# Two-layer trunk of convolution, masked attention and gated feed-forward

A Trainium2 kernel in raw Bass, and a series of changes to it. Each change is traced through the code, then its result is given.

Each of the `DEPTH` = 2 layers runs input projections, a 31-tap depthwise convolution, attention over 64 steps, an output projection and a gated feed-forward, with activations held channel-major in SBUF. PE forms each dense product from high and low halves in `split_product`, alternating between the two-bank PSUM tensors `mm[0]` and `mm[1]` for all but the down projection, while `stat_b` and `stat_s` take that one, transposes, channel sums and attention outputs. ACT makes the high halves, squares and copies out of PSUM; DVE makes the low halves, runs taps and adds results into `x`; Pool adds squares and takes inverse roots. Each engine has its own program, and counting semaphores are the only order between engines. Most waits name a running count through `at(l, per_layer, base, ...)`, so each increment must occur exactly as often as the layer totals say.

## The inputs

The reference program's inputs, by name, type and shape:

~~~text
x: float32 [1, 1024, 1024]
positions: int32 [1, 1024]
mix_norm_gain: float32 [2, 1024]
w_in: float32 [2, 1024, 2560]
q_norm_gain: float32 [2, 64]
k_norm_gain: float32 [2, 64]
conv_dw_kernel: float32 [2, 31, 512]
conv_dw_bias: float32 [2, 512]
conv_ln_gain: float32 [2, 512]
conv_ln_bias: float32 [2, 512]
w_out: float32 [2, 1024, 1024]
ffn_norm_gain: float32 [2, 1024]
w_up: float32 [2, 1024, 5632]
ffn_dw_kernel: float32 [2, 3, 5632]
ffn_dw_bias: float32 [2, 5632]
w_down: float32 [2, 2816, 1024]
~~~

## The kernel

This version passes the check below. Parts that the changes do not touch are left out, as marked.

~~~python
from contextlib import ExitStack
import numpy as np
import concourse.bass as bass
import concourse.mybir as mybir
F32 = mybir.dt.float32
F32R = mybir.dt.float32r
I32 = mybir.dt.int32
ALU = mybir.AluOpType
ACT = mybir.ActivationFunctionType
AX = mybir.AxisListType
P = 128
D_MODEL = 1024
SEQ = 1024
DEPTH = 2
HEADS = 8
HEAD_DIM = 64
ATTN = HEADS * HEAD_DIM
CONV_CH = D_MODEL - ATTN
TAPS = 31
PATTERNS = ((128, 1), (512, 4), (2048, 16))
ROPE_THETA = 10000.0
D_FF = 2816
FFN_TAPS = 3
EPS = 1e-6
NEG = -1e30
SCALE = HEAD_DIM ** -0.5
KT = D_MODEL // P
TB = SEQ // P
BANK = 512
CT = CONV_CH // P
PAIRS = HEADS // 2
HALF = HEAD_DIM // 2
HPT = P // HALF
QKG = 2 * HEADS // HPT
FT = D_FF // P
GROUPS = FT // 2
U_CONV, U_QK, U_V = 0, 2, 2 * CT + 2 * QKG
U_OUT = U_V + PAIRS
U_FFN = U_OUT + KT
UNITS = U_FFN + 3 * FT
M_PROJ, M_SCORE = 0, U_OUT
M_OUT = M_SCORE + HEADS * TB
M_UP = M_OUT + 2 * KT
MM = M_UP + 2 * FT
STAT_B = 2 + QKG + 2
SMALL = 2 + QKG + 1
B_QK, B_MEAN, B_LN, B_NORM2 = 1, 1 + QKG, 2 + QKG, 3 + QKG
S_QK, S_LN, S_NORM2 = 1, 1 + QKG, 2 + QKG
SQ_ADDS = KT // 2 - 1
QK_STORES = 16 * 4 * HPT * QKG
STEPS = HEADS * TB
O_AT = 22
BLOCKS = (0, 7, 1, 6, 2, 5, 3, 4)
DOWN = GROUPS * KT
X_UPD = 2 * KT + DOWN
C_PAR = TAPS + 3
F_PAR = FFN_TAPS + 1
assert CT == QKG
TAPS_OWN, TAPS_NEXT, TAPS_LATE, TAPS_ATTN = range(1, 9), range(9, 18), range(18, 20), range(20, TAPS)
TAPS_AT = (1, 0, 1, 0, 1, 1, 1, 1)
# ... lines 61 to 73 left out
FILLS = turn_schedule()
PT = len(FILLS)
assert PT % 2 == 0
LAST_FILL = [max(i for i, f in enumerate(FILLS) if f[1] == "p" and f[2] == n) for n in range(STEPS)]
# ... lines 78 to 85 left out
def trunk(nc, xT, positions, weights, gains, qk_gains, conv_par, ffn_par, inv_freq, mask, outT):
    ctx = ExitStack()
    with ctx:
        def sb(name, shape, dt=F32, to=ctx):
            return to.enter_context(nc.sbuf_tensor(name, shape, dt))
        def sem(name):
            return ctx.enter_context(nc.semaphore(name))
# ... lines 93 to 156 left out
        mm = [ctx.enter_context(nc.psum_tensor(f"mm{i}", [P, 2 * BANK], F32)) for i in range(2)]
        aux = [ctx.enter_context(nc.psum_tensor(f"aux{i}", [P, 2 * BANK], F32)) for i in range(2)]
        stat_b, stat_s = aux
        o_nat = rinv[:].rearrange("p (b c) -> p b c", b=TB)
        qk_scratch = nc.dram_tensor("qk_scratch", (2 * HEADS, 2, 2, HALF, SEQ), F32, kind="Internal").ap()
# ... lines 162 to 203 left out
        N_PARAMS = 4
        quarter = SEQ // HPT
        def at(l, per_layer, base, step=0, i=0):
            return l * per_layer + i * step + base
        def up_unit(g, n):
            return n if g == 0 else 6 * g - 2 + n
        def down_unit(g):
            return 8 + 6 * g if g < GROUPS - 1 else 3 * FT - 2
        def raw_count(l, base, step=0, i=0):
            return (l * (UNITS // 2) + i * (step // 2) + (base // 2 + 1)) * 16
        def plain(eng):
            eng.sem_inc(waits_passed, 1)
        block = ctx.enter_context(nc.Block())
        @block.sync
        def _(sp):
# ... lines 219 to 228 left out
            for dst, src in ((qkg, qk_gains), (cpar, conv_par), (fpar, ffn_par), (logcount, mask)):
                sp.dma_start(dst[:], src).then_inc(params_loaded, 16)
            for l in range(DEPTH):
                def load(slot, base, step=0, i=0):
                    sp.wait_ge(weights_split, at(l, UNITS, base + 1, step, i))
                    sp.dma_start(w_raw[slot][:], weights[l, i * step + base]).then_inc(raw_loaded[slot], 16)
                def load_pair(base, step=0, i=0):
                    load(0, base, step, i)
                    load(1, base + 1, step, i)
# ... lines 238 to 244 left out
                def load_head(b, h):
                    def rows(which, *part):
                        src = qk_scratch[(which * HEADS + h,) + part]
                        return src.rearrange("n d s -> (n d) s" if part else "a n d s -> (a n d) s")
# ... lines 249 to 264 left out
                load(0, 22)
                sp.wait_ge(mm_full, at(l, MM, U_OUT))
                load_head(1, 1)
                plain(sp)
                load(1, 23)
                for h in range(2, HEADS):
                    sp.wait_ge(mm_full, at(l, MM, M_SCORE + (h - 1) * TB))
                    load_head(h % 2, h)
                with sp.Fori(0, (UNITS - 24) // 2) as n:
# ... lines 274 to 279 left out
        def _(pe):
            pe.wait_ge(consts_ready, 3)
            plain(pe)
            def split_product(acc, w, operand, start, stop):
                wh, wl = w
                xh, xl = operand
                last = None
                for n, (a, b) in enumerate(((wh, xh), (wh, xl), (wl, xh))):
                    for half in range(2):
                        cols = slice(half * BANK, (half + 1) * BANK)
                        last = pe.matmul(acc[:, cols], a, b[:, cols], start=start and n == 0, stop=stop and n == 2)
                return last
            for l in range(DEPTH):
                def unit(slot, buf, ubase, mbase, ustep=0, mstep=0, i=0, norm=None, midway=None):
                    pe.wait_ge(weights_split, at(l, UNITS, ubase + 3, ustep, i))
                    pe.wait_ge(mm_read, at(l, MM, mbase + 1, mstep, i))
                    for k in range(KT):
                        cols = slice(k * P, (k + 1) * P)
                        if norm is not None:
                            pe.wait_ge(x_split, at(l, 2 * KT, norm * KT + k + 1))
                        if midway and k == KT // 2:
                            midway()
                        last = split_product(mm[buf], (w_hi[slot][:, cols], w_lo[slot][:, cols]),
                                             (x_hi[:, k, :], x_lo[:, k, :]), k == 0, k == KT - 1)
                    last.then_inc(mm_full, 1)
                def sums(sources, rhs, n, s0, step=0, i=0):
                    pe.wait_ge(small_read, at(l, SMALL, s0 + 1, step, i))
                    for b in range(TB):
                        for src in sources:
                            last = pe.matmul(stat_s[:, b * n:(b + 1) * n], src[:, b * P:(b + 1) * P], rhs,
                                             start=src is sources[0], stop=src is sources[-1])
                    last.then_inc(small_full, 1)
                def spread(wide, s0, b0, step=0, i=0):
                    pe.wait_ge(widened, at(l, SMALL, s0 + 1, step, i))
                    pe.wait_ge(statb_read, at(l, STAT_B, b0 + 1, step, i))
                    for b in range(TB):
                        last = pe.transpose(stat_b[:, b * P:(b + 1) * P], wide[:, b * P:(b + 1) * P], ident[:])
                    last.then_inc(statb_full, 1)
                def norm_sums(squares, norm, s0):
                    pe.wait_ge(sq_added, at(l, 2 * SQ_ADDS, (norm + 1) * SQ_ADDS))
                    pe.wait_ge(sq_added2, at(l, 2, norm + 1))
                    sums((squares[0], squares[KT // 2]), ones[:, 0:1], 1, s0)
                def first_units():
                    lead = 4 if l else 2
                    order = [(0, k) for k in range(lead)] + [(1, k) for k in range(lead)]
                    order += [(u, k) for k in range(lead, KT) for u in range(2)]
                    for u, k in order:
                        if k == 0:
                            pe.wait_ge(weights_split, at(l, UNITS, u + 3))
                            pe.wait_ge(mm_read, at(l, MM, u + 1))
                        if u == 0:
                            pe.wait_ge(x_split, at(l, 2 * KT, k + 1))
                            if k == (KT - 2 if l else KT - 1):
                                pe.wait_ge(down_read, at(l, DOWN, 2))
                                norm_sums(squares1, 0, 0)
                        cols = slice(k * P, (k + 1) * P)
                        last = split_product(mm[u], (w_hi[u][:, cols], w_lo[u][:, cols]),
                                             (x_hi[:, k, :], x_lo[:, k, :]), k == 0, k == KT - 1)
                        if k == KT - 1:
                            last.then_inc(mm_full, 1)
                def rope_tables():
                    pe.wait_ge(rope_sin, 2)
                    pe.wait_ge(statb_read, 2)
                    pe.wait_ge(small_read, 2)
                    for acc, src in ((stat_b, rope_s), (stat_s, rope_c)):
                        for c in range(HPT):
                            last = pe.matmul(acc[:, c * quarter:(c + 1) * quarter], rope_pattern[:, c * P:(c + 1) * P], src,
                                             start=True, stop=True)
                    last.then_inc(rope_full, 1)
                first_units()
                spread(sb_, 0, 0)
# ... lines 351 to 368 left out
                def turn_v(t):
                    pe.wait_ge(v_ready, at(l, PAIRS, t + 1))
                    if t == 0:
                        pe.wait_ge(small_read, at(l, SMALL, S_LN + 1))
                    else:
                        pe.wait_ge(v_turned, at(l, PAIRS, t))
                    src = v_raw[t]
                    for b in range(TB):
                        last = pe.transpose(stat_s[:, b * P:(b + 1) * P], src[:, b * P:(b + 1) * P], ident[:])
                    last.then_inc(v_turn_full, 1)
                turn_v(0)
                unit(0, 0, U_V + 2, U_V + 2)
# ... lines 381 to 383 left out
                def scores(n):
                    h, qb = n // TB, BLOCKS[n % TB]
                    b = h % 2
                    if n % TB == 0:
                        pe.wait_ge(head_loaded[b], at(l, 80 * HEADS // 2, 80 * (h // 2 + 1)))
                    pe.wait_ge(mm_read, at(l, MM, M_SCORE + n + 1))
                    keys = (qb // 2 + 1) * 2 * P
                    for a in range(0, keys, BANK):
                        z = min(a + BANK, keys)
                        for k in (k_hh, k_ll):
                            last = pe.matmul(mm[n % 2][:, a:z], q_st[b][:, qb * P:(qb + 1) * P], k[b][:, a:z],
                                             start=k is k_hh, stop=k is k_ll)
                    last.then_inc(mm_full, 1)
                def turn(f):
                    n, kind, which, a, z = FILLS[f]
                    bank = stat_b[:, f % 2 * BANK:(f % 2 + 1) * BANK]
                    pe.wait_ge(pt_read[f % 2], at(l, PT // 2, f // 2 + 1))
                    if kind == "p":
                        if which == 0:
                            pe.wait_ge(statb_read, at(l, STAT_B, B_MEAN + 1))
                        pe.wait_ge(exp_done, at(l, STEPS, which + 1))
                        blocks = [sc[which % 3][:, kb * P:(kb + 1) * P] for kb in range(a, z)]
                    else:
                        pe.wait_ge(o_read, at(l, HEADS, 2 * which + 4))
                        blocks = [o_nat[:, qb, :] for qb in range(a * 4, a * 4 + 4)]
                    for c, block_ in enumerate(blocks):
                        last = pe.transpose(bank[:, c * P:(c + 1) * P], block_, ident[:])
                    last.then_inc(pt_full, 1)
                def attend(n):
                    h, qb = n // TB, BLOCKS[n % TB]
                    b, hh = h // 2, h % 2
                    if n == 0:
                        pe.wait_ge(v_turned, at(l, PAIRS, PAIRS))
                    if n % TB == 0:
                        pe.wait_ge(o_read, at(l, HEADS, h + 1))
                    for bank in range(2):
                        fills = [f for f in range(LAST_FILL[n] + 1) if f % 2 == bank]
                        pe.wait_ge(pt_read[bank], at(l, PT // 2, len(fills) + 1))
                    out = stat_s[:, hh * BANK + qb * HEAD_DIM:hh * BANK + (qb + 1) * HEAD_DIM]
                    for kb in range(qb + 1):
                        last = pe.matmul(out, pT[n % 2][:, kb, :], vp[b][:, kb, hh * HEAD_DIM:(hh + 1) * HEAD_DIM],
                                         start=kb == 0, stop=kb == qb)
                    last.then_inc(step_done, 1)
                for n in range(STEPS + 9):
                    if n < STEPS:
                        scores(n)
                    if n == 0:
                        turn_v(3)
                        plain(pe)
                    for f in range(PT):
                        if FILLS[f][0] == n and FILLS[f][1] == "p":
                            turn(f)
                    if 3 <= n < STEPS + 3:
                        attend(n - 3)
                    for f in range(PT):
                        if FILLS[f][0] == n and FILLS[f][1] == "o":
                            turn(f)
                def out_unit(u, k0, midway=None):
                    pe.wait_ge(weights_split, at(l, UNITS, U_OUT + u + 3))
                    for b in range(2):
                        if midway and b:
                            midway()
                        pe.wait_ge(mm_read, at(l, MM, M_OUT + 2 * u + b + 1))
                        for k in range(4):
                            cols = slice((b * 4 + k) * P, (b * 4 + k + 1) * P)
                            last = split_product(mm[b], (w_hi[u % 2][:, cols], w_lo[u % 2][:, cols]),
                                                 (x_hi[:, k0 + k, :], x_lo[:, k0 + k, :]), k == 0, k == 3)
                        last.then_inc(mm_full, 1)
                pe.wait_ge(conv_y, at(l, CT, CT))
                pe.wait_ge(y_summed, at(l, CT - 2, CT - 2))
                for half in range(2):
                    cols = slice(half * BANK, (half + 1) * BANK)
                    pe.wait_ge(pt_read[half], at(l, PT // 2, PT // 2 + 1))
                    for src in (y_sum, y[:, CT - 1, :]):
                        last = pe.matmul(stat_b[:, cols], ones[:], src[:, cols], start=src is y_sum,
                                         stop=src is not y_sum)
                last.then_inc(statb_full, 1)
                pe.wait_ge(o_split, at(l, 2 * PAIRS, 2 * PAIRS))
                out_unit(0, 0)
                def ln_sums():
                    pe.wait_ge(ln_added, at(l, CT - 1, CT - 1))
                    pe.wait_ge(o_read, at(l, HEADS, HEADS + 2))
                    sums((tg[:],), ones[:, 0:1], 1, S_LN)
                out_unit(1, 0, midway=ln_sums)
                out_unit(2, 0, midway=lambda: spread(sb_, S_LN, B_LN))
                out_unit(3, 0)
                pe.wait_ge(mix_conv, at(l, CT, CT))
                for u in range(4, 8):
                    out_unit(u, 4)
                def up(g, n, j=0, **more):
                    unit(up_unit(g, n) % 3, n % 2, U_FFN + up_unit(g, n), M_UP + 4 * g + n, 12, 8, j, **more)
                def down(g, j=0):
                    f = down_unit(g)
                    pe.wait_ge(weights_split, at(l, UNITS, U_FFN + f + 4, 12, j))
                    pe.wait_ge(hidden_ready, at(l, FT, 2 * g + 3, 4, j))
                    for m in range(KT):
                        pe.wait_ge(down_read, at(l, DOWN, g * KT + m + 1, 2 * KT, j))
                        cols = slice(m * P, (m + 1) * P)
                        for k in range(2):
                            s = (f + k) % 3
                            last = split_product(aux[m % 2], (w_hi[s][:, cols], w_lo[s][:, cols]),
                                                 (h_hi[g % 2][:, k, :], h_lo[g % 2][:, k, :]), k == 0, k == 1)
                        last.then_inc(down_full, 1)
                def first_up_units():
                    order = [(n, k) for n in range(2) for k in range(4)] + [(0, 4), (0, 5), (1, 4), "sums", (1, 5)]
                    order += [(0, 6), (0, 7), "spread", (1, 6), (1, 7)]
                    for item in order:
                        if item == "sums":
                            norm_sums(squares2, 1, S_NORM2)
                            continue
                        if item == "spread":
                            spread(cv, S_NORM2, B_NORM2)
                            continue
                        n, k = item
                        if k == 0:
                            pe.wait_ge(weights_split, at(l, UNITS, U_FFN + n + 3))
                            pe.wait_ge(mm_read, at(l, MM, M_UP + n + 1))
                        if n == 0:
                            pe.wait_ge(x_split, at(l, 2 * KT, KT + k + 1))
                        cols = slice(k * P, (k + 1) * P)
                        last = split_product(mm[n], (w_hi[n][:, cols], w_lo[n][:, cols]),
                                             (x_hi[:, k, :], x_lo[:, k, :]), k == 0, k == KT - 1)
                        if k == KT - 1:
                            last.then_inc(mm_full, 1)
                first_up_units()
                up(0, 2)
# ... lines 510 to 520 left out
        def _(act):
# ... lines 522 to 528 left out
            for l in range(DEPTH):
                def hi(slot, base, step=0, i=0):
                    raw = base % 2
                    act.wait_ge(raw_loaded[raw], raw_count(l, base, step, i))
                    act.activation(w_hi[slot][:], w_raw[raw][:], ACT.Copy).then_inc(w_hi_ready, 1)
                def unit_done(mbase, mstep=0, i=0):
                    act.wait_ge(mm_full, at(l, MM, mbase + 1, mstep, i))
                def small_mean(width, s0, count, step=0, i=0, eps=EPS):
                    act.wait_ge(small_full, at(l, SMALL, s0 + 1, step, i))
                    if s0 == 0:
                        act.activation(eps_ms[:], stat_s[:, 0:width], ACT.Copy, bias=EPS * EPS, scale=EPS / count)
                    act.activation(small[:, 0:width], stat_s[:, 0:width], ACT.Copy, bias=eps,
                                   scale=1.0 / count).then_inc(small_read, 1)
                def widen(wide, n, s0, step=0, i=0):
                    act.wait_ge(pow_done, at(l, SMALL, s0 + 1, step, i))
                    act.activation(wide[:].rearrange("p (g w) -> p g w", g=TB * n),
                                   small[:, 0:TB * n].unsqueeze(2).broadcast_to([P, TB * n, P // n]),
                                   ACT.Copy).then_inc(widened, 1)
                def split_x(norm, t, updates):
                    act.wait_ge(x_updated, at(l, X_UPD, updates + t + 1))
                    act.activation(x_hi[:, t, :], x[:, t, :], ACT.Copy, scale=gain[:, l * 2 + norm, t:t + 1]
                                   ).then_inc(x_hi_ready, 1)
                def square(norm, t, squares):
                    if t >= KT - 2:
                        act.wait_ge(sq_added, at(l, 2 * SQ_ADDS, norm * SQ_ADDS + t - KT + 3))
                    act.activation(squares[t], x[:, t, :], ACT.Square).then_inc(x_sq, 1)
                hi(0, 0)
                for t in range(KT):
# ... lines 557 to 563 left out
                def read_rinv(b0):
                    act.wait_ge(statb_full, at(l, STAT_B, b0 + 1))
                    act.activation(rinv[:], stat_b[:], ACT.Copy).then_inc(statb_read, 1)
                def conv_gate(c):
                    act.wait_ge(gate_pre, at(l, CT, 1, 1, c))
                    act.activation(o2[:], o2[:], ACT.Sigmoid).then_inc(gate_sig, 1)
                def conv_first_tap(c):
                    act.wait_ge(conv_u, at(l, CT, 1, 1, c))
                    act.activation(y[:, c, :], u_pad[:, c, 0:SEQ], ACT.Identity, bias=cpar[:, l * CT + c, TAPS:TAPS + 1],
                                   scale=cpar[:, l * CT + c, 0:1]).then_inc(conv_first, 1)
                def qk_read(half, mbase, i=0):
                    unit_done(mbase + half, 4, i)
                    act.activation((ta, tg)[half][:], mm[half][:], ACT.Copy)
                    act.activation((sa, sb_)[half][:], mm[half][:], ACT.Square).then_inc(qk_copied, 1)
                    hi(half, mbase + half + 2, 4, i)
                def qk_norm(i):
                    small_mean(TB * HPT, S_QK, HEAD_DIM, 1, i, eps=0.0)
                    widen(sb_, HPT, S_QK, 1, i)
                def qk_split(i):
                    for n, (m, o) in enumerate(((m2, o1), (m4, o2))):
                        act.wait_ge(qk_roped, at(l, 2 * QKG, 1 + n, 2, i))
                        act.activation(m[:].bitcast(F32R), o[:], ACT.Copy).then_inc(qk_hi, 1)
# ... lines 586 to 612 left out
                def read_turned_v(t):
                    act.wait_ge(v_turn_full, at(l, PAIRS, t + 1))
                    if t == 3:
                        act.wait_ge(qk_stored, at(l, QK_STORES, QK_STORES + 16))
                    act.activation(v_home[t], stat_s[:], ACT.Copy).then_inc(v_turned, 1)
# ... lines 618 to 637 left out
                def read_turn(f):
                    n, kind, which, a, z = FILLS[f]
                    act.wait_ge(pt_full, at(l, PT, f + 1))
                    bank = stat_b[:, f % 2 * BANK:(f % 2 + 1) * BANK]
                    if kind == "p":
                        if which == 0:
                            act.wait_ge(qk_stored, at(l, QK_STORES, QK_STORES + 16))
                        if which >= 2:
                            act.wait_ge(step_done, at(l, STEPS, which - 1))
                        act.activation(pT[which % 2][:, a:z, :], bank[:, 0:(z - a) * P].rearrange(
                            "p (k q) -> p k q", q=P), ACT.Copy).then_inc(pt_read[f % 2], 1)
                    else:
                        act.activation(x_hi[:, which, a * BANK:(a + 1) * BANK], bank, ACT.Copy).then_inc(o_hi, 1)
                        act.activation(o_nat[:, a * 4:(a + 1) * 4, :], bank.rearrange("p (b c) -> p b c", c=P),
                                       ACT.Copy).then_inc(pt_read[f % 2], 1)
# ... lines 653 to 665 left out
                def out_done(u):
                    unit_done(M_OUT + 2 * u + 1)
                    hi(u % 2, U_OUT + u + 2)
# ... lines 669 to 708 left out
                def up(g, n, j=0, ahead=True):
                    f, q, t = up_unit(g, n), 4 * g + n, 2 * g + n // 2
                    unit_done(M_UP + q, 8, j)
                    if ahead:
                        hi(f % 3, U_FFN + f + 3, 12, j)
                    u, c = ((ug, cg), (uv, cv))[n % 2]
                    act.wait_ge(mm_read, at(l, MM, M_UP + q + 3, 8, j))
                    if n % 2:
                        act.wait_ge(hidden_ready, at(l, FT, t + 1, 4, j))
                    par = fpar[:, l * 2 * FT + q + j * 8, :]
                    act.activation(c[:], u[:, 2:2 + SEQ], ACT.Identity, bias=par[:, 3:4], scale=par[:, 2:3]
                                   ).then_inc(tap_first, 1)
                    act.wait_ge(taps_done, at(l, 2 * FT, q + 1, 8, j))
                    if n % 2 == 0:
                        act.activation(cg[:], cg[:], ACT.Silu).then_inc(gate_ready, 1)
                    else:
                        act.wait_ge(hidden_f32, at(l, FT, t + 1, 4, j))
                        act.activation(h_hi[g % 2][:, n // 2, :], cv[:], ACT.Copy).then_inc(hidden_hi, 1)
# ... lines 727 to 737 left out
        def _(dve):
# ... lines 739 to 779 left out
            for l in range(DEPTH):
                def lo(slot, base, step=0, i=0):
                    dve.wait_ge(w_hi_ready, at(l, UNITS, base + 1, step, i))
                    dve.tensor_tensor(w_lo[slot][:], w_raw[base % 2][:], w_hi[slot][:].bitcast(F32),
                                      ALU.subtract).then_inc(weights_split, 1)
                def add_to_x(m, buf, full, read, fbase, per, fstep=0, i=0, layer=l):
                    dve.wait_ge(full, at(layer, per, fbase + 1, fstep, i))
                    t = x[:, m, :]
                    dve.tensor_tensor(t, t, buf[:], ALU.add).then_inc(read, 1)
                    dve.drain().then_inc(x_updated, 1)
                def split_x(norm, t):
                    dve.wait_ge(x_hi_ready, at(l, 2 * KT, norm * KT + t + 1))
                    dve.scalar_tensor_tensor(x_lo[:, t, :], x[:, t, :], gain[:, l * 2 + norm, t:t + 1],
                                             x_hi[:, t, :].bitcast(F32), ALU.mult, ALU.subtract).then_inc(x_split, 1)
                def scaled(dst, buf, mbase, mstep=0, i=0):
                    dve.wait_ge(mm_full, at(l, MM, mbase + 1, mstep, i))
                    dve.tensor_tensor(dst, mm[buf][:], rinv[:], ALU.mult).then_inc(mm_read, 1)
                def add_square(t, squares, norm):
                    dve.wait_ge(x_sq, at(l, 2 * KT, norm * KT + t + 1))
                    add = dve.tensor_tensor(squares[KT // 2], squares[KT // 2], squares[t], ALU.add)
                    if t == KT - 1:
                        add.then_inc(sq_added2, 1)
                    dve.drain()
                def first_splits(t):
                    split_x(0, t)
                    if t > KT // 2 + 1:
                        add_square(t - 1, squares1, 0)
                def add_first_square(t):
                    dve.wait_ge(x_sq, t + 1)
                    dve.tensor_tensor(squares1[0], squares1[0], squares1[t], ALU.add).then_inc(sq_added, 1)
                    dve.drain()
                if l == 0:
                    lo(0, 0)
                    for t in range(KT):
                        if t == 1:
# ... lines 815 to 819 left out
                else:
# ... lines 821 to 829 left out
                    add_square(KT - 1, squares1, 0)
                def taps(c, which):
                    for j in which:
                        dve.scalar_tensor_tensor(y[:, c, :], u_pad[:, c, j:j + SEQ], cpar[:, l * CT + c, j:j + 1],
                                                 y[:, c, :], ALU.mult, ALU.add)
                        dve.drain()
                def conv_value(c, mbase, i=0):
                    scaled(u_pad[:, c, TAPS - 1:], 0, mbase, 4, i)
                    lo(0, mbase + 2, 4, i)
# ... lines 839 to 843 left out
                def conv_gated(c):
                    dve.wait_ge(gate_sig, at(l, CT, 1, 1, c))
                    dve.tensor_tensor(u_pad[:, c, TAPS - 1:], u_pad[:, c, TAPS - 1:], o2[:], ALU.mult
                                      ).then_inc(conv_u, 1)
                    dve.drain()
                def qk_read(mbase, i=0, between=None):
                    dve.wait_ge(qk_copied, at(l, 2 * QKG, mbase // 2, 2, i))
                    dve.sem_inc(mm_read, 1)
# ... lines 852 to 856 left out
                def qk_norm(i):
# ... lines 858 to 861 left out
                    dve.drain()
                def qk_rope(i, read_v=None):
                    dve.wait_ge(qk_stored, at(l, QK_STORES, 16, QK_STORES // QKG, i))
                    dve.tensor_tensor(o1[:], ta[:], cos[:], ALU.mult)
# ... lines 866 to 871 left out
                    dve.tensor_tensor(o1[:], o1[:], m2[:], ALU.subtract).then_inc(qk_roped, 1)
                    dve.tensor_tensor(o2[:], o2[:], m4[:], ALU.add).then_inc(qk_roped, 1)
                    dve.drain()
                def qk_split(i):
                    for n, (m, o) in enumerate(((m2, o1), (m4, o2))):
                        dve.wait_ge(qk_hi, at(l, 2 * QKG, 1 + n, 2, i))
                        dve.tensor_tensor(o[:].bitcast(F32R), o[:], m[:], ALU.subtract).then_inc(qk_lo, 1)
# ... lines 879 to 889 left out
                if l == 0:
                    dve.wait_ge(rope_full, 1)
                    dve.tensor_copy(sin[:], stat_b[:]).then_inc(rope_ready, 1)
                    dve.tensor_copy(cos[:], stat_s[:]).then_inc(rope_ready, 1)
                dve.wait_ge(rope_ready, 2)
# ... lines 895 to 907 left out
                def v_read(t):
                    scaled(v_raw[t][:], t % 2, U_V + t)
                    dve.drain().then_inc(v_ready, 1)
# ... lines 911 to 916 left out
                lo(1, U_V + 3)
                dve.wait_ge(v_turn_full, at(l, PAIRS, 1))
                qk_rope(QKG - 1, read_v=lambda: v_read(1))
                qk_split(QKG - 1)
                v_read(2)
                lo(0, U_V + 4)
                for c in range(CT // 2):
                    taps(c, TAPS_LATE)
                dve.wait_ge(v_turn_full, at(l, PAIRS, 2))
                v_read(3)
                def add_mask(n):
                    keys = (BLOCKS[n % TB] + 1) * P
                    dve.wait_ge(mm_full, at(l, MM, M_SCORE + n + 1))
                    if n == 2:
                        dve.wait_ge(qk_stored, at(l, QK_STORES, QK_STORES + 16))
# ... lines 932 to 934 left out
                    dve.tensor_tensor_reduce(sc[n % 3][:, 0:keys], mm[n % 2][:, 0:keys],
                                             logcount[:, SEQ - keys:SEQ], -SCALE, 3e38, ALU.add, ALU.min,
                                             neg_max[:, n % 4:n % 4 + 1]).then_inc(mm_read, 1)
                def read_turn(f):
                    n, kind, which, a, z = FILLS[f]
                    if kind == "p":
                        return
                    fills = [g for g in range(f + 1) if g % 2 == f % 2]
                    dve.wait_ge(pt_read[f % 2], at(l, PT // 2, len(fills) + 1))
                    out = (slice(None), which, slice(a * BANK, (a + 1) * BANK))
                    dve.tensor_tensor(x_lo[out], rinv[:, a * BANK:(a + 1) * BANK], x_hi[out].bitcast(F32),
                                      ALU.subtract)
                    dve.drain().then_inc(o_split, 1)
                def read_out(h):
                    hh = h % 2
                    dve.wait_ge(step_done, at(l, STEPS, (h + 1) * TB))
                    dve.reciprocal(row_rec, row_sum[:, hh, :])
                    dve.drain()
                    dve.tensor_tensor(o_nat[:, :, hh * HEAD_DIM:(hh + 1) * HEAD_DIM],
                                      stat_s[:, hh * BANK:(hh + 1) * BANK].rearrange("p (b c) -> p b c", b=TB),
                                      row_rec.unsqueeze(2).broadcast_to([P, TB, HEAD_DIM]),
                                      ALU.mult).then_inc(o_read, 1)
                attn_taps = [(c, j) for c in range(CT) for j in (TAPS_ATTN if c < CT // 2 else range(18, TAPS))]
                for n in range(STEPS + 9):
                    if n < STEPS:
# ... lines 960 to 962 left out
                        for c, j in [attn_taps.pop(0) for _ in range(min(TAPS_AT[n % TB], len(attn_taps)))]:
                            ch = c
                            dve.scalar_tensor_tensor(y[:, ch, :], u_pad[:, ch, j:j + SEQ],
                                                     cpar[:, l * CT + ch, j:j + 1], y[:, ch, :], ALU.mult, ALU.add)
                            done = dve.drain()
                            if j == TAPS_ATTN[-1]:
                                done.then_inc(conv_y, 1)
                    for f in range(PT):
                        if FILLS[f][0] == n:
                            read_turn(f)
                    if n >= 11 and (n - 11) % TB == 0:
                        read_out((n - 11) // TB)
                def out_add(u):
                    for b in range(2):
                        add_to_x(u % 4 * 2 + b, mm[b], mm_full, mm_read, M_OUT + 2 * u + b, MM)
                dve.wait_ge(statb_full, at(l, STAT_B, B_MEAN + 1))
                for c in range(CT):
                    dve.scalar_tensor_tensor(y[:, c, :], stat_b[:], -1.0 / CONV_CH, y[:, c, :], ALU.mult,
                                             ALU.add).then_inc(ln_centered, 1)
                dve.drain().then_inc(statb_read, 1)
                for u in range(2):
                    out_add(u)
                    lo(u % 2, U_OUT + 2 + u)
                dve.wait_ge(statb_read, at(l, STAT_B, B_LN + 2))
                for c in range(CT):
                    dve.tensor_tensor(y[:, c, :], y[:, c, :], rinv[:], ALU.mult).then_inc(ln_scaled, 1)
                out_add(2)
                lo(0, U_OUT + 4)
                for c in range(CT):
                    dve.wait_ge(ln_hi, at(l, CT, c + 1))
                    dve.tensor_tensor(x_lo[:, PAIRS + c, :], y[:, c, :], x_hi[:, PAIRS + c, :].bitcast(F32),
                                      ALU.subtract).then_inc(mix_conv, 1)
                for u in range(3, 6):
                    out_add(u)
                    lo(u % 2, U_OUT + 2 + u)
                for t in range(4):
                    split_x(1, t)
                out_add(6)
                lo(0, U_FFN)
                add_square(5, squares2, 1)
                out_add(7)
                for t in range(4, KT):
                    split_x(1, t)
                    if t == 5:
                        lo(1, U_FFN + 1)
                for t in range(6, KT):
                    add_square(t, squares2, 1)
                lo(2, U_FFN + 2)
                dve.memset(ug[:, 0:FFN_TAPS - 1], 0.0)
                dve.memset(uv[:, 0:FFN_TAPS - 1], 0.0)
                dve.drain()
                dve.wait_ge(statb_read, at(l, STAT_B, B_NORM2 + 2))
                def up(g, n, j=0, ahead=True, between=()):
                    f, q, t = up_unit(g, n), 4 * g + n, 2 * g + n // 2
                    between = list(between)
                    def other_work():
                        if between:
                            between.pop(0)()
                    u, c = ((ug, cg), (uv, cv))[n % 2]
                    par = fpar[:, l * 2 * FT + q + j * 8, :]
                    scaled(u[:, 2:2 + SEQ], n % 2, M_UP + q, 8, j)
                    if ahead:
                        lo(f % 3, U_FFN + f + 3, 12, j)
                    dve.drain()
                    other_work()
                    dve.wait_ge(tap_first, at(l, 2 * FT, q + 1, 8, j))
                    dve.scalar_tensor_tensor(c[:], u[:, 1:1 + SEQ], par[:, 1:2], c[:], ALU.mult, ALU.add)
                    dve.drain()
                    other_work()
                    dve.scalar_tensor_tensor(c[:], u[:, 0:SEQ], par[:, 0:1], c[:], ALU.mult, ALU.add
                                             ).then_inc(taps_done, 1)
                    dve.drain()
                    if n % 2:
                        other_work()
                        dve.wait_ge(gate_ready, at(l, FT, t + 1, 4, j))
                        dve.tensor_tensor(cv[:], cv[:], cg[:], ALU.mult).then_inc(hidden_f32, 1)
                        dve.drain()
                        other_work()
                        dve.wait_ge(hidden_hi, at(l, FT, t + 1, 4, j))
                        dve.tensor_tensor(h_lo[g % 2][:, n // 2, :], cv[:], h_hi[g % 2][:, n // 2, :].bitcast(F32),
                                          ALU.subtract).then_inc(hidden_ready, 1)
                    assert not between
                def down(g, m, j=0):
                    return lambda: add_to_x(m, aux[m % 2], down_full, down_read, g * KT + m, DOWN, 2 * KT, j)
# ... lines 1047 to 1062 left out
        def _(pool):
# ... lines 1064 to 1077 left out
            for l in range(DEPTH):
                def rsqrt(width, s0, step=0, i=0):
                    pool.wait_ge(small_read, at(l, SMALL, s0 + 2, step, i))
                    pool.tensor_tensor(small[:, 0:width], small[:, 0:width], neghalf[:].broadcast_to([P, width]),
                                       ALU.pow).then_inc(pow_done, 1)
                def add_squares(squares, norm):
                    for t in range(1, KT // 2):
                        pool.wait_ge(x_sq, at(l, 2 * KT, norm * KT + t + 1))
                        pool.tensor_tensor(squares[0], squares[0], squares[t], ALU.add).then_inc(sq_added, 1)
                        pool.drain()
                if l:
                    add_squares(squares1, 0)
                rsqrt(TB, 0)
                with pool.Fori(0, QKG) as i:
                    pool.wait_ge(qk_copied, at(l, 2 * QKG, 2, 2, i))
                    pool.tensor_tensor(sa[:], sa[:], sb_[:], ALU.add).then_inc(qk_sqsum, 1)
                    pool.wait_ge(small_read, at(l, SMALL, S_QK + 2, 1, i))
                    by_head = small[:].rearrange("p (b h) -> p b h", h=HPT)
                    pool.tensor_tensor(by_head, by_head, eps_ms[:].unsqueeze(2).broadcast_to([P, TB, HPT]), ALU.add)
                    pool.drain()
                    rsqrt(TB * HPT, S_QK, 1, i)
                for c in range(1, CT - 1):
                    pool.wait_ge(conv_y, at(l, CT, c + 1))
                    pool.tensor_tensor(y_sum, y[:, 0, :] if c == 1 else y_sum, y[:, c, :], ALU.add
                                       ).then_inc(y_summed, 1)
                    pool.drain()
                for c in range(1, CT):
                    pool.wait_ge(ln_sq, at(l, CT, c + 1))
                    pool.tensor_tensor(tg[:], sa[:] if c == 1 else tg[:], (sa, sb_)[c % 2][:], ALU.add
                                       ).then_inc(ln_added, 1)
                    pool.drain()
                rsqrt(TB, S_LN)
                add_squares(squares2, 1)
                rsqrt(TB, S_NORM2)
def _columns():
# ... lines 1113 to 1121 left out
    return np.stack(units)
def _tiles(w, cols):
    n = len(cols)
    t = w[:, cols].reshape(KT, P, n, P)
    return t.transpose(2, 1, 0, 3).reshape(n, P, KT * P)
def _per_channel(a, tiles):
    d, n, _ = a.shape
    return np.ascontiguousarray(a.reshape(d, n, tiles, P).transpose(3, 0, 2, 1).reshape(P, d * tiles, n))
def _logcount():
    dist = np.arange(P)[:, None] + SEQ - P - np.arange(SEQ)[None, :]
    count = sum(((dist >= 0) & (dist % d == 0) & (dist <= w)).astype(np.int64) for w, d in PATTERNS)
    return np.where(count > 0, np.log(np.maximum(count, 1)) / SCALE, NEG).astype(np.float32)
def kernel(x, positions, mix_norm_gain, w_in, q_norm_gain, k_norm_gain, conv_dw_kernel, conv_dw_bias, conv_ln_gain,
# ... lines 1135 to 1164 left out
    ins = {
        "xT": a["x"][0].T, "positions": a["positions"].reshape(SEQ), "weights": weights, "gains": gains,
        "qk_gains": qk, "conv_par": conv_par, "ffn_par": ffn_par, "inv_freq": np.tile(freq, HPT)[:, None],
# ... lines 1168 to 1171 left out
    aps = {k: nc.dram_tensor(k, v.shape, mybir.dt.from_np(v.dtype), kind="ExternalInput").ap() for k, v in ins.items()}
    out = nc.dram_tensor("outT", (D_MODEL, SEQ), F32, kind="ExternalOutput").ap()
# ... lines 1174 to 1177 left out
~~~

## The check

Each version is built for the chip and then run in the instruction-level simulator with its race detector on. The run must end, and the outputs must be finite and agree with the reference within bounds. A version can fail by a data race (a PSUM bank conflict among them), a semaphore race, a deadlock, NaN or inf, wrong values, a read of memory that it has not written, or a refusal by the build. The simulator fills memory that was never written with NaN and refuses most reads of bytes that still belong to an earlier tile.

## Change 1, to the kernel above

This one passes the check and is taken as given; some later changes start from it.

~~~diff
--- before.py
+++ after.py
@@ -424,7 +424,20 @@
                         last = pe.matmul(out, pT[n % 2][:, kb, :], vp[b][:, kb, hh * HEAD_DIM:(hh + 1) * HEAD_DIM],
                                          start=kb == 0, stop=kb == qb)
                     last.then_inc(step_done, 1)
+                def out_part(u, b, which, k0):
+                    pe.wait_ge(weights_split, at(l, UNITS, U_OUT + u + 3))
+                    pe.wait_ge(mm_read, at(l, MM, M_OUT + 2 * u + b + 1))
+                    for k in which:
+                        cols = slice((b * 4 + k) * P, (b * 4 + k + 1) * P)
+                        last = split_product(mm[b], (w_hi[u % 2][:, cols], w_lo[u % 2][:, cols]),
+                                             (x_hi[:, k0 + k, :], x_lo[:, k0 + k, :]), k == 0, k == 3)
+                    if k == 3:
+                        last.then_inc(mm_full, 1)
                 for n in range(STEPS + 9):
+                    if n == STEPS + 2:
+                        pe.wait_ge(o_split, at(l, 2 * PAIRS, 2 * PAIRS - 2))
+                    if n in (STEPS + 2, STEPS + 3):
+                        out_part(0, 0, [n - STEPS - 2], 0)
                     if n < STEPS:
                         scores(n)
                     if n == 0:
@@ -438,38 +451,33 @@
                     for f in range(PT):
                         if FILLS[f][0] == n and FILLS[f][1] == "o":
                             turn(f)
-                def out_unit(u, k0, midway=None):
-                    pe.wait_ge(weights_split, at(l, UNITS, U_OUT + u + 3))
-                    for b in range(2):
-                        if midway and b:
-                            midway()
-                        pe.wait_ge(mm_read, at(l, MM, M_OUT + 2 * u + b + 1))
-                        for k in range(4):
-                            cols = slice((b * 4 + k) * P, (b * 4 + k + 1) * P)
-                            last = split_product(mm[b], (w_hi[u % 2][:, cols], w_lo[u % 2][:, cols]),
-                                                 (x_hi[:, k0 + k, :], x_lo[:, k0 + k, :]), k == 0, k == 3)
-                        last.then_inc(mm_full, 1)
-                pe.wait_ge(conv_y, at(l, CT, CT))
-                pe.wait_ge(y_summed, at(l, CT - 2, CT - 2))
+                    if n == STEPS + 8:
+                        out_part(0, 0, [2], 0)
+                pe.wait_ge(y_summed, at(l, CT - 1, CT - 1))
                 for half in range(2):
                     cols = slice(half * BANK, (half + 1) * BANK)
                     pe.wait_ge(pt_read[half], at(l, PT // 2, PT // 2 + 1))
-                    for src in (y_sum, y[:, CT - 1, :]):
-                        last = pe.matmul(stat_b[:, cols], ones[:], src[:, cols], start=src is y_sum,
-                                         stop=src is not y_sum)
+                    last = pe.matmul(stat_b[:, cols], ones[:], y_sum[:, cols], start=True, stop=True)
                 last.then_inc(statb_full, 1)
                 pe.wait_ge(o_split, at(l, 2 * PAIRS, 2 * PAIRS))
-                out_unit(0, 0)
+                out_part(0, 0, [3], 0)
+                out_part(0, 1, range(4), 0)
                 def ln_sums():
                     pe.wait_ge(ln_added, at(l, CT - 1, CT - 1))
                     pe.wait_ge(o_read, at(l, HEADS, HEADS + 2))
                     sums((tg[:],), ones[:, 0:1], 1, S_LN)
-                out_unit(1, 0, midway=ln_sums)
-                out_unit(2, 0, midway=lambda: spread(sb_, S_LN, B_LN))
-                out_unit(3, 0)
-                pe.wait_ge(mix_conv, at(l, CT, CT))
-                for u in range(4, 8):
-                    out_unit(u, 4)
+                out_part(1, 0, range(4), 0)
+                out_part(1, 1, range(2), 0)
+                ln_sums()
+                out_part(1, 1, range(2, 4), 0)
+                out_part(2, 0, range(4), 0)
+                spread(sb_, S_LN, B_LN)
+                out_part(2, 1, range(4), 0)
+                for u in range(3, 8):
+                    if u == 4:
+                        pe.wait_ge(mix_conv, at(l, CT, CT))
+                    for b in range(2):
+                        out_part(u, b, range(4), u // 4 * 4)
                 def up(g, n, j=0, **more):
                     unit(up_unit(g, n) % 3, n % 2, U_FFN + up_unit(g, n), M_UP + 4 * g + n, 12, 8, j, **more)
                 def down(g, j=0):
@@ -972,21 +980,25 @@
                             read_turn(f)
                     if n >= 11 and (n - 11) % TB == 0:
                         read_out((n - 11) // TB)
-                def out_add(u):
-                    for b in range(2):
+                def out_add(u, parts=range(2)):
+                    for b in parts:
                         add_to_x(u % 4 * 2 + b, mm[b], mm_full, mm_read, M_OUT + 2 * u + b, MM)
                 dve.wait_ge(statb_full, at(l, STAT_B, B_MEAN + 1))
                 for c in range(CT):
                     dve.scalar_tensor_tensor(y[:, c, :], stat_b[:], -1.0 / CONV_CH, y[:, c, :], ALU.mult,
                                              ALU.add).then_inc(ln_centered, 1)
+                    if c == 1:
+                        out_add(0, [0])
                 dve.drain().then_inc(statb_read, 1)
-                for u in range(2):
-                    out_add(u)
-                    lo(u % 2, U_OUT + 2 + u)
+                out_add(0, [1])
+                lo(0, U_OUT + 2)
+                out_add(1)
+                lo(1, U_OUT + 3)
+                out_add(2, [0])
                 dve.wait_ge(statb_read, at(l, STAT_B, B_LN + 2))
                 for c in range(CT):
                     dve.tensor_tensor(y[:, c, :], y[:, c, :], rinv[:], ALU.mult).then_inc(ln_scaled, 1)
-                out_add(2)
+                out_add(2, [1])
                 lo(0, U_OUT + 4)
                 for c in range(CT):
                     dve.wait_ge(ln_hi, at(l, CT, c + 1))
@@ -995,9 +1007,12 @@
                 for u in range(3, 6):
                     out_add(u)
                     lo(u % 2, U_OUT + 2 + u)
-                for t in range(4):
+                for t in range(2):
                     split_x(1, t)
-                out_add(6)
+                out_add(6, [0])
+                for t in range(2, 4):
+                    split_x(1, t)
+                out_add(6, [1])
                 lo(0, U_FFN)
                 add_square(5, squares2, 1)
                 out_add(7)
@@ -1096,7 +1111,7 @@
                     pool.tensor_tensor(by_head, by_head, eps_ms[:].unsqueeze(2).broadcast_to([P, TB, HPT]), ALU.add)
                     pool.drain()
                     rsqrt(TB * HPT, S_QK, 1, i)
-                for c in range(1, CT - 1):
+                for c in range(1, CT):
                     pool.wait_ge(conv_y, at(l, CT, c + 1))
                     pool.tensor_tensor(y_sum, y[:, 0, :] if c == 1 else y_sum, y[:, c, :], ALU.add
                                        ).then_inc(y_summed, 1)
~~~

## Change 2, on top of change 1

This one passes the check and is taken as given; some later changes start from it.

~~~diff
--- before.py
+++ after.py
@@ -316,9 +316,8 @@
                         last = pe.transpose(stat_b[:, b * P:(b + 1) * P], wide[:, b * P:(b + 1) * P], ident[:])
                     last.then_inc(statb_full, 1)
                 def norm_sums(squares, norm, s0):
-                    pe.wait_ge(sq_added, at(l, 2 * SQ_ADDS, (norm + 1) * SQ_ADDS))
                     pe.wait_ge(sq_added2, at(l, 2, norm + 1))
-                    sums((squares[0], squares[KT // 2]), ones[:, 0:1], 1, s0)
+                    sums((squares[KT // 2],), ones[:, 0:1], 1, s0)
                 def first_units():
                     lead = 4 if l else 2
                     order = [(0, k) for k in range(lead)] + [(1, k) for k in range(lead)]
@@ -493,7 +492,7 @@
                                                  (h_hi[g % 2][:, k, :], h_lo[g % 2][:, k, :]), k == 0, k == 1)
                         last.then_inc(down_full, 1)
                 def first_up_units():
-                    order = [(n, k) for n in range(2) for k in range(4)] + [(0, 4), (0, 5), (1, 4), "sums", (1, 5)]
+                    order = [(n, k) for n in range(2) for k in range(4)] + [(0, 4), (0, 5), (1, 4), (1, 5), "sums"]
                     order += [(0, 6), (0, 7), "spread", (1, 6), (1, 7)]
                     for item in order:
                         if item == "sums":
@@ -804,10 +803,12 @@
                     dve.tensor_tensor(dst, mm[buf][:], rinv[:], ALU.mult).then_inc(mm_read, 1)
                 def add_square(t, squares, norm):
                     dve.wait_ge(x_sq, at(l, 2 * KT, norm * KT + t + 1))
-                    add = dve.tensor_tensor(squares[KT // 2], squares[KT // 2], squares[t], ALU.add)
+                    dve.tensor_tensor(squares[KT // 2], squares[KT // 2], squares[t], ALU.add)
+                    dve.drain()
                     if t == KT - 1:
-                        add.then_inc(sq_added2, 1)
-                    dve.drain()
+                        dve.wait_ge(sq_added, at(l, 2 * SQ_ADDS, (norm + 1) * SQ_ADDS))
+                        dve.tensor_tensor(squares[KT // 2], squares[KT // 2], squares[0], ALU.add).then_inc(sq_added2, 1)
+                        dve.drain()
                 def first_splits(t):
                     split_x(0, t)
                     if t > KT // 2 + 1:
~~~

## Change 3, on top of change 1

~~~diff
--- before.py
+++ after.py
@@ -998,7 +998,7 @@
                 dve.wait_ge(statb_read, at(l, STAT_B, B_LN + 2))
                 for c in range(CT):
                     dve.tensor_tensor(y[:, c, :], y[:, c, :], rinv[:], ALU.mult).then_inc(ln_scaled, 1)
-                out_add(2, [1])
+                out_add(2)
                 lo(0, U_OUT + 4)
                 for c in range(CT):
                     dve.wait_ge(ln_hi, at(l, CT, c + 1))
~~~

The change makes DVE's second call for output unit 2 run `out_add` over both parts instead of part 1 alone. Two things are to be checked: whether each part of unit 2 is added from `mm` into `x` exactly once, and whether the increments of `mm_read` and `x_updated` stay in step with the counts that PE and ACT await.

`out_add(2, [0])` still stands before DVE's wait for `statb_read` at `B_LN + 2`. In layer 0 it awaits `mm_full` at 84 + 4 + 1 = 89, adds `mm[0]` into tile 4 of `x` and raises `mm_read`. After the four `ln_scaled` products `out_add(2)` begins at b = 0 again. Its count 89 is already reached, so it reads `mm[0]` at once. Part 0 is added twice, part 1 once.

PE awaits `mm_read` at 1 and 2 for units 0 and 1 before any read, so the count runs two ahead. `out_part(3, 0, ...)` asks for 84 + 6 + 1 = 91, which is 89 reads, and the first `out_add(2, [0])` is the 89th. Its weights come from `lo(1, U_OUT + 3)`, issued earlier still. Nothing therefore orders PE's `start` write to `mm[0]` after DVE's second read of it.

The Trainium skill's PSUM page calls this pairing on one bank and quadrant a collision. The surplus `mm_read` also frees `out_part(3, 1, ...)` one read early, but PE reaches that later, so the race on `mm[0]` comes first.

Verdict: it fails with a data race.

Result: the version failed with a data race.

~~~text
PsumBankConflict: PSUM bank conflict (core 0): PE WRITE(mm0) and the earlier DVE READ(mm0) both use PSUM bank 0, partitions 0-31, and nothing orders them: the earlier instruction is DVE instruction #409 and engine PE is only synchronized with DVE instructions through #404. Two engines may not access one 2048-byte PSUM bank within the same 32-partition quadrant at the same time, reads included and whether or not their bytes overlap (here partitions 0-127 on DVE and 0-127 on PE): the bank is one single-ported RAM per partition and the hardware does not arbitrate. On trn2 the NEFF runs to completion and NRT reports TRAINIUM_NC_ERROR_TYPE_PSUM_COLLISION (NRT_EXEC_COMPLETED_WITH_ERR, code 1004), a colliding read can return corrupted data and a colliding Activation or DVE write is mostly dropped; measured for every pairing of a PE write, an Activation read or write and a DVE read or write in one block, clean across quadrants and across banks. Order the two with a semaphore wait, or put them on different banks. (neuron-cc's scheduler fences such pairs, in a pass concourse does not run; Tile serializes the accesses to each PSUM bank.)
[cut]
~~~

## Change 4, on top of change 2

~~~diff
--- before.py
+++ after.py
@@ -316,8 +316,9 @@
                         last = pe.transpose(stat_b[:, b * P:(b + 1) * P], wide[:, b * P:(b + 1) * P], ident[:])
                     last.then_inc(statb_full, 1)
                 def norm_sums(squares, norm, s0):
+                    pe.wait_ge(sq_added, at(l, 2 * SQ_ADDS, (norm + 1) * SQ_ADDS))
                     pe.wait_ge(sq_added2, at(l, 2, norm + 1))
-                    sums((squares[KT // 2],), ones[:, 0:1], 1, s0)
+                    sums((squares[0], squares[KT // 2]), ones[:, 0:1], 1, s0)
                 def first_units():
                     lead = 4 if l else 2
                     order = [(0, k) for k in range(lead)] + [(1, k) for k in range(lead)]
~~~

The change makes `norm_sums` wait on `sq_added` again and sum both `squares[0]` and `squares[KT // 2]` into `stat_s`, while `add_square` stays as it is. Two things are to be checked: whether the `sq_added` and `sq_added2` waits cover the last writes to both tiles, and whether each of the `KT` squares enters the sum in `stat_s` exactly once.

`add_square` for tile 7 finishes its first addition, drains, awaits `sq_added` at `(norm + 1) * SQ_ADDS`, and only then issues the fold of `squares[0]` into `squares[KT // 2]`, which carries `sq_added2`. The fold only reads `squares[0]`, whose last write is the third `sq_added` of that norm. PE awaits both counts before `sums`, so both tiles are final when read and the order holds.

`squares[0]` holds the squares of tiles 0 to 3. `squares[KT // 2]` starts as tile 4, gains tiles 5, 6 and 7, and then gains `squares[0]`, so it holds all eight. `sums` gives the matmul from `squares[0]` `start=True` and lets the one from `squares[KT // 2]` accumulate on it. `stat_s` thus receives tiles 0 to 3 twice and tiles 4 to 7 once: twelve tile contributions for eight.

`small_mean` still scales by `1.0 / count`, and Pool raises the result to `neghalf`. With tiles of equal energy the mean square is 1.5 times its true value and `rinv` 0.82 of its value, in both norms of both layers, so the outputs are wrong.

Verdict: it gives wrong values.

Result: the version gave wrong values.

~~~text
output 0 (1, 1024, 1024): relative error 4.538e-01 (under 2e-2 is asked for); farthest at (0, 474, 92): 18.783315658569336 for 41.264923095703125
~~~

## Change 5, to the kernel above

~~~diff
--- before.py
+++ after.py
@@ -1096,7 +1096,7 @@
                     pool.tensor_tensor(by_head, by_head, eps_ms[:].unsqueeze(2).broadcast_to([P, TB, HPT]), ALU.add)
                     pool.drain()
                     rsqrt(TB * HPT, S_QK, 1, i)
-                for c in range(1, CT - 1):
+                for c in range(1, CT):
                     pool.wait_ge(conv_y, at(l, CT, c + 1))
                     pool.tensor_tensor(y_sum, y[:, 0, :] if c == 1 else y_sum, y[:, c, :], ALU.add
                                        ).then_inc(y_summed, 1)
~~~

The change extends Pool's `y_sum` loop by one pass, so that it also adds channel tile `CT - 1`. Two things are to be checked: whether each tile of `y` enters the mean in `stat_b` exactly once, and whether PE's wait for `y_summed` at `at(l, CT - 2, CT - 2)` orders its read of `y_sum` after Pool's last write in each layer.

PE accumulates the mean from two sources, `for src in (y_sum, y[:, CT - 1, :])`, with `CT` = 4. Pool's passes now run for c = 1, 2 and 3, so a finished `y_sum` holds tiles 0 to 3, and the second matmul brings tile 3 again. Tiles 0 to 2 enter once and tile 3 twice, a wrong mean in itself.

Each pass raises `y_summed` once, three in a layer. PE's `pe.wait_ge(y_summed, at(l, CT - 2, CT - 2))` asks for 2 in layer 0, which the pass for c = 2 supplies. PE also awaits `conv_y` at 4, the very count that frees Pool's pass for c = 3. That count releases both engines and orders neither behind the other: Pool may rewrite `y_sum` while PE streams it into `stat_b`, and the `pt_read` waits say nothing about Pool. In layer 1 PE asks for 4, and three are left from layer 0, so two passes are uncovered.

The unordered read is PE's first matmul of this mean in layer 0. It precedes any comparison of outputs, so the data race on `y_sum` is met before the doubled tile.

Verdict: it fails with a data race.

Result: the version failed with a data race.

~~~text
RaceCondition: Single-core race (core 0)
READ(u_pad) without proper synchronization with prior op WRITE(u_pad) which is Pool instruction #24, but this READ is only synchronized with Pool instructions through #23.
Prior Instruction I-12652 :  PL TensorTensor wait:S[conv_y]>=4 out=[dt.float32@u_pad_set:[[4216, 128], [1, 1024]]] in=[dt.float32@u_pad_set:[[4216, 128], [1, 1024]], dt.float32@y_set+3072:[[4096, 128], [1, 1024]]] op=AluOpType.add  update:S[y_summed]++1
Current Instruction I-2636 :  PE Matmult wait:S[pt_read0]>=53 out=[dt.float32@aux0_set:[[1024, 128], [1, 512]]] in=[dt.float32@u_pad_set:[[4216, 128], [1, 512]], dt.float32@ones_set:[[128, 128], [1, 128]]] start_tensor_calc=True stop_tensor_calc=False tile_size=(128, 128) tile_position=(0, 0) 
~~~

## Change 6, on top of change 2

~~~diff
--- before.py
+++ after.py
@@ -492,7 +492,7 @@
                                                  (h_hi[g % 2][:, k, :], h_lo[g % 2][:, k, :]), k == 0, k == 1)
                         last.then_inc(down_full, 1)
                 def first_up_units():
-                    order = [(n, k) for n in range(2) for k in range(4)] + [(0, 4), (0, 5), (1, 4), (1, 5), "sums"]
+                    order = [(n, k) for n in range(2) for k in range(4)] + [(0, 4), (0, 5), (1, 4), "sums", (1, 5)]
                     order += [(0, 6), (0, 7), "spread", (1, 6), (1, 7)]
                     for item in order:
                         if item == "sums":
~~~

The change moves `"sums"` in `first_up_units` ahead of the product `(1, 5)`, leaving the single-tile `norm_sums` in place. Two things are to be checked: whether `sq_added2` can be raised by DVE while PE has yet to issue `(1, 5)`, and whether the matmuls into `stat_s` leave the open accumulation groups in `mm[0]` and `mm[1]` intact.

In `first_up_units` a product waits for weights and `mm_read` only `if k == 0`, for `x_split` only `if n == 0`, and raises `mm_full` only `if k == KT - 1`. The product (1, 5) meets none of these, so it raises no count of its own that another engine could await. DVE raises `sq_added2` in `add_square(7, squares2, 1)`, after `out_add(7)`, the splits of tiles 4 to 7 and `lo(1, U_FFN + 1)`. The PE work behind `out_add(7)`, the output units, lies ahead of `first_up_units`. The awaited count thus arrives with (1, 5) unissued, and the operands of (1, 5) are already covered by the `x_split` wait of (0, 5).

At `"sums"` the group in `mm[0]` has taken k = 0 to 5 and that in `mm[1]` k = 0 to 4. The sums write columns 0 to 7 of `stat_s`, a separate PSUM tensor. By the Trainium skill's PSUM page, a matmul that starts a group clears written-bits only in the 2 KiB bank it writes. The bits of both `mm` tensors stay set, so (1, 5) adds to its partial sum, and each one-source column sum is complete in one matmul.

Verdict: it passes the check.

Result: the version passed the check.
